# Output stage: quarter-row residual loads with prefetch, and row-tile finishing spread over the second half

A Trainium2 kernel in raw Bass for eight cores, reviewed for correctness before it was run.

## The reference

~~~python
import jax, jax.numpy as jnp
from jax import lax
import numpy as np
D_MODEL = 4096
BATCH = 1
SEQ = 8192
DEPTH = 1
HEAD_DIM = 128
N_Q_HEADS = D_MODEL // HEAD_DIM
N_KV_HEADS = max(N_Q_HEADS // 4, 1)
GROUP = N_Q_HEADS // N_KV_HEADS
ATTN_WIDTH = N_Q_HEADS * HEAD_DIM
KV_WIDTH = N_KV_HEADS * HEAD_DIM
WINDOW = 128
BLOCK = 128
ROPE_THETA = 500000.0
ROT_DIM = HEAD_DIM // 4
CONV_WIDTH = D_MODEL
CONV_K = 3
RMS_EPS = 1e-6
Q_END = ATTN_WIDTH
K_END = Q_END + KV_WIDTH
V_END = K_END + KV_WIDTH
AG_END = V_END + ATTN_WIDTH
CB_END = AG_END + CONV_WIDTH
CC_END = CB_END + CONV_WIDTH
CX_END = CC_END + CONV_WIDTH
CG_END = CX_END + CONV_WIDTH
MA_END = CG_END + D_MODEL
MB_END = MA_END + D_MODEL
IN_COLS = MB_END
kernel_name = "hybrid_gated_swa_shortconv_encoder"
def rms_norm(x, gain):
    x32 = x.astype(jnp.float32)
    y = x32 * lax.rsqrt(jnp.mean(x32 * x32, axis=-1, keepdims=True) + RMS_EPS)
    return (y * gain.astype(jnp.float32)).astype(x.dtype)
def partial_rotary(t, cos, sin):
    half = ROT_DIM // 2
    t32 = t[..., :ROT_DIM].astype(jnp.float32)
    t1, t2 = t32[..., :half], t32[..., half:]
    c, s = cos[None, :, None, :], sin[None, :, None, :]
    rot = jnp.concatenate([t1 * c - t2 * s, t2 * c + t1 * s], axis=-1).astype(t.dtype)
    return jnp.concatenate([rot, t[..., ROT_DIM:]], axis=-1)
def windowed_gqa_sink(q, k, v, sink):
    b, s = q.shape[0], q.shape[1]
    nb = s // BLOCK
    qb = q.reshape(b, nb, BLOCK, N_KV_HEADS, GROUP, HEAD_DIM)
    def band(t):
        tp = jnp.pad(t, ((0, 0), (BLOCK, BLOCK), (0, 0), (0, 0)))
        tp = tp.reshape(b, nb + 2, BLOCK, N_KV_HEADS, HEAD_DIM)
        return jnp.concatenate([tp[:, :-2], tp[:, 1:-1], tp[:, 2:]], axis=2)
    kb, vb = band(k), band(v)
    scale = HEAD_DIM ** -0.5
    scores = jnp.einsum('bnqhgd,bnkhd->bnhgqk', qb, kb,
                        preferred_element_type=jnp.float32) * scale
    blk = jnp.arange(nb)[:, None, None]
    qpos = blk * BLOCK + jnp.arange(BLOCK)[None, :, None]
    kpos = (blk - 1) * BLOCK + jnp.arange(3 * BLOCK)[None, None, :]
    valid = (jnp.abs(kpos - qpos) <= WINDOW) & (kpos >= 0) & (kpos < s)
    scores = jnp.where(valid[None, :, None, None], scores, -jnp.inf)
    sink_b = sink.astype(jnp.float32).reshape(N_KV_HEADS, GROUP)[None, None, :, :, None, None]
    m = jnp.maximum(jnp.max(scores, axis=-1, keepdims=True), sink_b)
    p = jnp.exp(scores - m)
    denom = jnp.sum(p, axis=-1, keepdims=True) + jnp.exp(sink_b - m)
    probs = (p / denom).astype(v.dtype)
    out = jnp.einsum('bnhgqk,bnkhd->bnqhgd', probs, vb)
    return out.reshape(b, s, ATTN_WIDTH)
def centred_short_conv(u, w, bias):
    up = jnp.pad(u, ((0, 0), (1, 1), (0, 0)))
    return up[:, :-2] * w[0] + up[:, 1:-1] * w[1] + up[:, 2:] * w[2] + bias
def setup_inputs(seed: int = 0) -> dict:
    key = jax.random.key(seed)
    ks = jax.random.split(key, 12)
    f32 = jnp.float32
    x = jax.random.normal(ks[0], (BATCH, SEQ, D_MODEL), f32)
    norm_pre = 1.0 + 0.05 * jax.random.normal(ks[1], (DEPTH, D_MODEL), f32)
    w_in = jax.random.normal(ks[2], (DEPTH, D_MODEL, IN_COLS), f32) * D_MODEL ** -0.5
    b_merge = 0.1 * jax.random.normal(ks[3], (DEPTH, 2 * D_MODEL), f32)
    attn_sink = 0.5 * jax.random.normal(ks[4], (DEPTH, N_Q_HEADS), f32)
    conv_w = jax.random.normal(ks[5], (DEPTH, CONV_K, CONV_WIDTH), f32) * CONV_K ** -0.5
    conv_b = 0.05 * jax.random.normal(ks[6], (DEPTH, CONV_WIDTH), f32)
    w_attn_out = jax.random.normal(ks[7], (DEPTH, ATTN_WIDTH, D_MODEL), f32) * ATTN_WIDTH ** -0.5
    w_conv_out = jax.random.normal(ks[8], (DEPTH, CONV_WIDTH, D_MODEL), f32) * CONV_WIDTH ** -0.5
    w_out = jax.random.normal(ks[9], (DEPTH, D_MODEL, D_MODEL), f32) * D_MODEL ** -0.5
    norm_post = 1.0 + 0.05 * jax.random.normal(ks[10], (DEPTH, D_MODEL), f32)
    return {"x": x, "norm_pre": norm_pre, "w_in": w_in, "b_merge": b_merge,
            "attn_sink": attn_sink, "conv_w": conv_w, "conv_b": conv_b,
            "w_attn_out": w_attn_out, "w_conv_out": w_conv_out, "w_out": w_out,
            "norm_post": norm_post}
def reference(x, norm_pre, w_in, b_merge, attn_sink, conv_w, conv_b,
              w_attn_out, w_conv_out, w_out, norm_post):
    b, s, _ = x.shape
    pos = jnp.arange(s, dtype=jnp.float32)
    inv_freq = ROPE_THETA ** (-jnp.arange(0, ROT_DIM, 2, dtype=jnp.float32) / ROT_DIM)
    ang = pos[:, None] * inv_freq[None, :]
    cos, sin = jnp.cos(ang), jnp.sin(ang)
    for l in range(DEPTH):
        h = rms_norm(x, norm_pre[l])
        p = h @ w_in[l]
        q = p[..., :Q_END].reshape(b, s, N_Q_HEADS, HEAD_DIM)
        k = p[..., Q_END:K_END].reshape(b, s, N_KV_HEADS, HEAD_DIM)
        v = p[..., K_END:V_END].reshape(b, s, N_KV_HEADS, HEAD_DIM)
        attn_gate = p[..., V_END:AG_END]
        conv_bg = p[..., AG_END:CB_END]
        conv_cg = p[..., CB_END:CC_END]
        conv_x = p[..., CC_END:CX_END]
        conv_gate = p[..., CX_END:CG_END]
        merge_logits = p[..., CG_END:MB_END] + b_merge[l]
        q = partial_rotary(q, cos.astype(jnp.float32), sin.astype(jnp.float32))
        k = partial_rotary(k, cos.astype(jnp.float32), sin.astype(jnp.float32))
        a = windowed_gqa_sink(q, k, v, attn_sink[l])
        y_a = (a * jax.nn.silu(attn_gate)) @ w_attn_out[l]
        c = centred_short_conv(conv_cg * conv_x, conv_w[l], conv_b[l])
        y_b = (conv_bg * c * jax.nn.silu(conv_gate)) @ w_conv_out[l]
        g = jax.nn.sigmoid(merge_logits)
        m = g[..., :D_MODEL] * y_a + g[..., D_MODEL:] * y_b
        o = m @ w_out[l]
        x = x + rms_norm(o, norm_post[l])
    return x
~~~

## The kernel before

This version passed the check below.

Parts that the change does not touch are left out, as marked.

~~~python
import numpy as np
import ml_dtypes
from contextlib import ExitStack
import concourse.bass as bass
import concourse.mybir as mybir
from concourse.bass_utils import run_bass_kernel_spmd
F32 = mybir.dt.float32
BF16 = mybir.dt.bfloat16
AF = mybir.ActivationFunctionType
ALU = mybir.AluOpType
AX = mybir.AxisListType
D = 4096
S = 8192
NCORES = 8
TOK = S // NCORES
EXT = TOK + 256
KC = D // 128
HD = 128
NQH = 32
NKVH = 8
EPS = 1e-6
SCALE = HD ** -0.5
NSLOT = 4
T_Q = 0
T_K = 32
T_V = 40
T_AG = 48
T_CB = 80
T_CC = 112
T_CX = 144
T_CG = 176
T_MA = 208
T_MB = 240
N_IN = 272
SB_CONST = 16512
SB_RING = SB_CONST + 6144
SB_X = SB_RING + NSLOT * 8192
SB_R = SB_X + KC * EXT * 2
SB_R2 = SB_R + KC * TOK * 2
SB_END = 229344
ENGS = ("pe", "act", "dve", "pool", "sp")
COMPUTE = ("pe", "act", "dve")
# ... lines 43 to 46 left out
class Ctx:
    def __init__(self, nc, es):
        self.nc = nc
        self.es = es
        self.esem = {e: Sem(es.enter_context(nc.semaphore("sq_" + e))) for e in COMPUTE}
        self.waited = {e: {} for e in ENGS}
        self.ops = {e: [] for e in ENGS}
    def new_sem(self, name):
        return Sem(self.es.enter_context(self.nc.semaphore(name)))
    def _waits(self, eng, waits):
        best = {}
        for t in waits:
# ... lines 59 to 61 left out
        for s, v in best.items():
            if self.waited[eng].get(s, 0) < v:
                self.waited[eng][s] = v
                out.append((s.h, v))
        return out
    def op(self, eng, fn, waits=(), signal=True):
        w = self._waits(eng, waits)
        inc = None
        ticket = None
# ... lines 71 to 76 left out
        return ticket
    def dma(self, eng, out, in_, dsem, waits=()):
        w = self._waits(eng, waits)
        dsem.count += 16
        self.ops[eng].append((lambda e: e.dma_start(out=out, in_=in_), w, (dsem.h, 16)))
        return (dsem, dsem.count)
    def wait_only(self, eng, waits):
        w = self._waits(eng, waits)
        if w:
            self.ops[eng].append((None, w, None))
# ... lines 87 to 115 left out
class Ring:
    def __init__(self, cx, slots):
        self.cx = cx
        self.slots = slots
        self.lds = {e: [cx.new_sem("wld_%s%d" % (e, i)) for i in range(len(slots))] for e in ("pool", "sp")}
        self.free = [None] * len(slots)
        self.n = 0
    def load(self, src, eng="pool", waits=()):
        i = self.n % len(self.slots)
        self.n += 1
        t = self.cx.dma(eng, self.slots[i][:], src, self.lds[eng][i], waits=[self.free[i]] + list(waits))
        return i, t
def fl(*ts):
# ... lines 129 to 135 left out
def build_nc():
    nc = bass.Bass("TRN2", target_bir_lowering=False)
    din = lambda name, shape, dt=F32: nc.dram_tensor(name, shape, dt, kind="ExternalInput").ap()
    x_ext = din("x_ext", [EXT, D])
    w_in = din("w_in", [N_IN, 128, D])
    w_a = din("w_a", [KC, 128, D])
# ... lines 142 to 146 left out
    convb_d = din("convb", [128, KC])
    gpost_d = din("gpost", [128, D])
    gprebc_d = din("gprebc", [128, D])
    identb_d = din("identb", [128, 128], BF16)
# ... lines 151 to 155 left out
    out_d = nc.dram_tensor("out", [TOK, D], F32, kind="ExternalOutput").ap()
    dscr = lambda name, shape, dt: nc.dram_tensor(name, shape, dt, kind="Internal").ap()
    ag_sp = dscr("ag_sp", [KC, 128, TOK], BF16)
    ma_sp = dscr("ma_sp", [KC, 128, TOK], F32)
    gb_sp = dscr("gb_sp", [KC, 128, TOK], F32)
    wo_bf = dscr("wo_bf", [KC, 128, D], BF16)
    with ExitStack() as es:
        cx = Ctx(nc, es)
        at = lambda name, shape, dt, off: nc.alloc_sbuf_tensor_at(name, shape, dt, offset=off)
        cur = [SB_CONST]
        def const(name, shape, dt):
            n = shape[1] * (4 if dt == F32 else 2)
            t = at(name, shape, dt, cur[0])
            cur[0] += (n + 31) // 32 * 32
            assert cur[0] <= SB_RING
            return t
        bm = const("bm_s", [128, 64], F32)
        sinkb = const("sink_s", [128, NQH], F32)
        esink = const("esink_s", [128, NQH], F32)
        convw = const("convw_s", [128, 3 * KC], F32)
        convb = const("convb_s", [128, KC], F32)
        identb = const("identb_s", [128, 128], BF16)
        onesb = const("onesb_s", [128, 128], BF16)
        masks = const("masks_s", [128, 512], BF16)
        rmat = const("rmat_s", [128, 128], F32)
        ssq = const("ssq_s", [128, 64], F32)
        rso = const("rso_s", [128, 32], F32)
        st = const("st_s", [128, 40], F32)
        def region(base):
            pos = [base]
            def take(name, shape, dt):
                n = (4 if dt == F32 else 2)
                for s_ in shape[1:]:
                    n *= s_
                t = at(name, shape, dt, pos[0])
                pos[0] += (n + 31) // 32 * 32
                assert pos[0] <= SB_END, name
                return t
            return take
        slots = [at("wr%d" % i, [128, D], BF16, SB_RING + i * 8192) for i in range(NSLOT)]
        ring = Ring(cx, slots)
        banks = [es.enter_context(nc.psum_tensor("bank%d" % i, [128, 512], F32)) for i in range(8)]
        bfree = [[] for _ in range(8)]
        csem = cx.new_sem("const")
        xsem = [cx.new_sem("xld%d" % i) for i in range(2)]
        gsem = cx.new_sem("gprel")
        gsem2 = cx.new_sem("gpostl")
        tsem = cx.new_sem("tabs")
        ksem = cx.new_sem("kswap")
        ldq = [cx.new_sem("ldq%d" % i) for i in range(8)]
        spl = [cx.new_sem("spl%d" % i) for i in range(2)]
        gbs = [cx.new_sem("gbs%d" % i) for i in range(2)]
        mas = [cx.new_sem("mas%d" % i) for i in range(2)]
        wsem = cx.new_sem("wocast")
        osem = [cx.new_sem("ost%d" % i) for i in range(8)]
        xrs = [cx.new_sem("xr%d" % i) for i in range(3)]
        hT = at("hT", [128, KC, EXT], BF16, SB_X)
        OWN2 = [(128, 512), (640, 512)]
        OWNL = [(0, 512), (512, 512)]
        PAIRS = [(0, 1), (2, 3), (4, 5), (6, 7)]
        rhs_h = lambda kc, tok0, n: hT[:, kc, tok0:tok0 + n]
        def proj(src, rhs_fn, chunks, inter=None, every=4, kc_waits=None):
            si, lt = ring.load(src)
            wt = ring.slots[si][:].rearrange("p (k c) -> p k c", c=128)
            ticket = None
            for kc in range(KC):
                for ci, (tok0, n, bi) in enumerate(chunks):
                    waits = []
                    if kc == 0:
                        waits = fl(lt, bfree[bi])
                    if kc_waits is not None and ci == 0 and kc in kc_waits:
                        waits = waits + list(kc_waits[kc])
                    lastm = kc == KC - 1 and ci == len(chunks) - 1
                    fn = (lambda e, o=banks[bi][:, 0:n], l=wt[:, kc, :], r=rhs_fn(kc, tok0, n), s=(kc == 0), p=(kc == KC - 1):
                          e.matmul(o, l, r, start=s, stop=p))
                    ticket = cx.op("pe", fn, waits=waits, signal=lastm)
                if inter is not None and kc % every == every - 1 and kc != KC - 1:
                    next(inter, None)
            ring.free[si] = ticket
            return ticket
        P = region(SB_R)
        xt = [P("xt%d" % i, [128, D], F32) for i in range(2)]
        hnb = [P("hnb%d" % i, [128, D], BF16) for i in range(2)]
        junk = P("junk0", [128, D], BF16)
        gbc = P("gbc", [128, D], F32)
        ct = None
        for (s_t, d_t) in [(bm, bm_d), (sinkb, sink_d), (convw, convw_d), (convb, convb_d), (identb, identb_d),
                           (onesb, onesb_d), (masks, masks_d), (rmat, rm_d)]:
            ct = cx.dma("sp", s_t[:], d_t, csem)
        tgb = cx.dma("sp", gbc[:], gprebc_d, gsem)
        xt_free = [None, None]
        hn_free = [None, None]
        bbf = [banks[i][:].bitcast(BF16) for i in range(8)]
        junk_free = None
        for t in range(10):
            b = t % 2
            lt = cx.dma("sp", xt[b][:], x_ext[t * 128:(t + 1) * 128, :], xsem[b], waits=fl(xt_free[b]))
            t_sq = cx.op("act", lambda e, b=b, t=t: e.activation(junk[:], xt[b][:], AF.Square, accum_out=st[:, t:t + 1]),
                         waits=fl(lt, junk_free))
            junk_free = t_sq
            t1 = cx.op("dve", lambda e, t=t: e.tensor_scalar(st[:, 10 + t:11 + t], st[:, t:t + 1], 1.0 / D, EPS,
                                                              ALU.mult, ALU.add), waits=[t_sq])
            t2 = cx.op("act", lambda e, t=t: e.activation(st[:, 20 + t:21 + t], st[:, 10 + t:11 + t], AF.Sqrt),
                       waits=[t1])
            t3 = cx.op("dve", lambda e, t=t: e.reciprocal(st[:, 30 + t:31 + t], st[:, 20 + t:21 + t]), waits=[t2])
            t4 = cx.op("dve", lambda e, b=b, t=t: e.scalar_tensor_tensor(
                hnb[b][:], xt[b][:], st[:, 30 + t:31 + t], gbc[:], ALU.mult, ALU.mult),
                waits=fl(t3, lt, tgb, hn_free[b]))
            xt_free[b] = [t4, t_sq]
            tp = None
            for g in range(4):
                bi = b * 4 + g
                for i in range(8):
                    kc = g * 8 + i
                    tp = cx.op("pe", lambda e, bi=bi, i=i, b=b, kc=kc: e.transpose(
                        bbf[bi][:, i * 128:(i + 1) * 128], hnb[b][:, kc * 128:(kc + 1) * 128], identb[:]),
                        waits=fl(t4, ct, bfree[bi]) if i == 0 else (), signal=(i == 7))
                src = bbf[bi][:, :].rearrange("p (k d) -> p k d", d=128)
                dst = hT[:, g * 8:(g + 1) * 8, t * 128:(t + 1) * 128]
                if g % 2 == 0:
                    ev = cx.op("act", lambda e, src=src, dst=dst: e.activation(dst, src, AF.Copy), waits=[tp])
                else:
                    ev = cx.op("dve", lambda e, src=src, dst=dst: e.tensor_copy(dst, src), waits=[tp])
                bfree[bi] = [ev]
            hn_free[b] = tp
        cx.wait_only("pe", fl(bfree))
        P = region(SB_R)
        kT = P("kT", [128, NKVH, EXT], BF16)
# ... lines 284 to 287 left out
        P = region(att_base)
# ... lines 289 to 293 left out
        fence = cx.done("pe", "act", "dve")
        tc1 = cx.dma("sp", cosT[:], cos_d, tsem, waits=fence)
        tc2 = cx.dma("sp", sinS[:], sin_d, tsem, waits=fence)
        cx.wait_only("act", cx.done("dve"))
        cx.wait_only("dve", cx.done("act"))
# ... lines 299 to 303 left out
        for ti in range(16):
# ... lines 305 to 311 left out
            if isk:
                for i, (tok0, n) in enumerate(CH3):
                    ea = cx.op("act", lambda e, g=g, i=i, tok0=tok0, n=n, bs=bs: e.activation(
                        kT[:, g, tok0:tok0 + n], banks[bs[i]][:, 0:n], AF.Copy), waits=[tk])
                    ed = cx.op("act", lambda e, i=i, tok0=tok0, n=n, bs=bs: e.activation(
                        k32[0:32, tok0:tok0 + n], banks[bs[i]][0:32, 0:n], AF.Copy), waits=fl(tk, k_post))
                    bfree[bs[i]] = [ed]
                d1 = cx.dma("sp", ksw[0:16, :], k32[16:32, :], ksem, waits=fl(ed, k_post))
                d2 = cx.dma("sp", ksw[16:32, :], k32[0:16, :], ksem, waits=fl(ed, k_post))
                o1 = cx.op("dve", lambda e: e.tensor_tensor(kt1[:], k32[:], cosT[:], ALU.mult),
                           waits=fl(ed, tc1, tc2, k_post))
# ... lines 323 to 326 left out
            else:
                vb = ti % 2
                for i, (tok0, n) in enumerate(CH3):
                    ea = cx.op("act", lambda e, vb=vb, i=i, tok0=tok0, n=n, bs=bs: e.activation(
                        vT_sb[vb][:, tok0:tok0 + n], banks[bs[i]][:, 0:n], AF.Copy), waits=fl(tk, vsb_free[vb]))
                    bfree[bs[i]] = [ea]
                def post(g=g, vb=vb, ea=ea):
                    for t in range(10):
                        bi = 6 + t // 5
                        tpt = cx.op("pe", lambda e, bi=bi, t=t, vb=vb: e.transpose(
                            bbf[bi][:, (t % 5) * 128:(t % 5 + 1) * 128], vT_sb[vb][:, t * 128:(t + 1) * 128], identb[:]),
                            waits=fl(ea, bfree[bi]) if t % 5 == 0 else (), signal=(t % 5 == 4))
                        if t % 5 == 4:
                            c1 = cx.op("dve", lambda e, g=g, bi=bi, t=t: e.tensor_copy(
                                vtok[:, t - 4:t + 1, g * 128:(g + 1) * 128],
                                bbf[bi][:, 0:640].rearrange("p (t d) -> p t d", d=128)), waits=[tpt])
                            bfree[bi] = [c1]
                    vsb_free[vb] = tpt
                pending = post
        pending()
        P = region(att_base)
# ... lines 348 to 355 left out
        agout = [P("agout%d" % i, [128, TOK], BF16) for i in range(2)]
        cx.wait_only("act", cx.done("dve", "pe"))
        cx.wait_only("dve", cx.done("act", "pe"))
        t_es = cx.op("act", lambda e: e.activation(esink[:], sinkb[:], AF.Exp), waits=[ct])
        A = (0, 1)
        B = (2, 3)
# ... lines 362 to 377 left out
        def attention(h):
# ... lines 379 to 382 left out
            for hf in range(2):
                tiles = list(range(4 * hf, 4 * hf + 6))
                info = {}
                def emit_S(t):
# ... lines 387 to 389 left out
                    N = (n_hi - n_lo + 1) * 128
# ... lines 391 to 404 left out
                    ts = cx.op("pe", lambda e, sb_=sb_, t=t, n_lo=n_lo, N=N: e.matmul(
                        sb_[:, 0:N], kT[:, g, t * 128:(t + 1) * 128], qT[hb][:, n_lo * 128:n_lo * 128 + N],
                        start=True, stop=True), waits=fl(q_ready[hb], s_free[si]), signal=(len(mlist) == 0))
                    for k_, (off, mi) in enumerate(mlist):
                        lastm = (k_ == len(mlist) - 1)
# ... lines 410 to 417 left out
                def emit_PV(t):
# ... lines 419 to 421 left out
                    cx.op("pe", lambda e, t=t, pi=pi, c0=c0, N=N, first=first: e.matmul(
                        banks[6][:, c0:c0 + N], vtok[:, t, g * 128:(g + 1) * 128], pT[pi][:, 0:N],
                        start=first, stop=True, skip_group_check=True),
                        waits=fl(te, acc_free if first else None), signal=False)
                    td = cx.op("pe", lambda e, pi=pi, c0=c0, N=N, first=first: e.matmul(
                        banks[7][:, c0:c0 + N], onesb[:], pT[pi][:, 0:N],
# ... lines 428 to 443 left out
                e4 = cx.op("dve", lambda e, hf=hf, hb=hb: e.tensor_tensor(
                    agout[hb][:, hf * 512:(hf + 1) * 512], agf[:], sg[hb][:, hf * 512:(hf + 1) * 512],
                    ALU.mult), waits=fl(e3, sg_ready[hb], ag_free[hb]))
                acc_free = [e3, e1]
                rden_free = e3
                agf_free = e4
            q_free[hb] = last_s
            sg_free[hb] = e4
            dsp = cx.dma("sp", ag_sp[h], agout[hb][:], spl[hb], waits=[e4])
            ag_free[hb] = dsp
            ag_spill.append(dsp)
        for h in range(NQH + 1):
            gen = attention(h - 1) if h >= 1 else None
            if h < NQH:
# ... lines 458 to 460 left out
                for i in range(2):
                    ea = cx.op("act", lambda e, hb=hb, i=i: e.activation(
                        qT[hb][:, i * 512:(i + 1) * 512], banks[A[i]][:, :], AF.Copy), waits=fl(tq, q_free[hb]))
                    ed = cx.op("act", lambda e, i=i: e.activation(
                        q32[:, i * 512:(i + 1) * 512], banks[A[i]][:, :], AF.Copy), waits=fl(tq, rot_free))
                def rot_hook(hb=hb, ea=ea, ed=ed):
                    nonlocal A_free, rot_free
                    for i in range(2):
                        tr = cx.op("pe", lambda e, i=i: e.matmul(
                            banks[A[i]][:, :], rmat[:], q32[:, i * 512:(i + 1) * 512], start=True, stop=True),
                            waits=fl(ea, ed, ct), signal=(i == 1))
                    for i in range(2):
                        ev = cx.op("act", lambda e, i=i: e.activation(
                            qsw[:, i * 512:(i + 1) * 512], banks[A[i]][0:32, :], AF.Copy), waits=fl(tr, rot_free))
                    o1 = cx.op("dve", lambda e: e.tensor_tensor(q32[0:32, :], q32[0:32, :], cosT[:, 128:128 + TOK],
                                                                ALU.mult), waits=fl(tr, ed, rot_free))
                    o2 = cx.op("dve", lambda e: e.tensor_tensor(qsw[:], qsw[:], sinS[:, 128:128 + TOK], ALU.mult),
                               waits=fl(ev, rot_free))
                    o3 = cx.op("dve", lambda e, hb=hb: e.tensor_tensor(qT[hb][0:32, :], q32[0:32, :], qsw[:], ALU.add),
                               waits=fl(o1, o2, ea, q_free[hb]))
# ... lines 481 to 501 left out
                for i in range(2):
                    a1 = cx.op("act", lambda e, i=i: e.activation(
                        sgt[:, i * 512:(i + 1) * 512], banks[B[i]][:, :], AF.Exp, scale=-1.0), waits=fl(tg, sgt_free))
                    a2 = cx.op("act", lambda e, i=i: e.activation(
                        sgt[:, i * 512:(i + 1) * 512], sgt[:, i * 512:(i + 1) * 512], AF.Ln, bias=1.0), waits=[a1])
                    ea = cx.op("act", lambda e, i=i: e.activation(
                        sgt[:, i * 512:(i + 1) * 512], sgt[:, i * 512:(i + 1) * 512], AF.Exp, scale=-1.0), waits=[a2])
                    eb = cx.op("dve", lambda e, hb=hb, i=i: e.tensor_tensor(
                        sg[hb][:, i * 512:(i + 1) * 512], banks[B[i]][:, :], sgt[:, i * 512:(i + 1) * 512],
                        ALU.mult), waits=fl(ea, sg_free[hb]))
                sgt_free = eb
                B_free = [ea, eb]
# ... lines 514 to 526 left out
        P = region(SB_R)
# ... lines 528 to 551 left out
        def emit_YA(j):
            pa = pair()
            tY = proj(w_a[j], rhs_ag, [(tok0, n, pa[i]) for i, (tok0, n) in enumerate(OWNL)],
                      kc_waits=({q * 4: [lds[q]] for q in range(8)} if j == 0 else None))
            for i in range(2):
                vm = cx.op("dve", lambda e, i=i, j=j, pa=pa: e.tensor_tensor(
                    mst[j % 2][:, i * 512:(i + 1) * 512], banks[pa[i]][:, :], gA[j % 2][:, i * 512:(i + 1) * 512],
                    ALU.mult), waits=fl(tY, gA_ready[j % 2], mst_free[j % 2]))
                bfree[pa[i]] = [vm]
            gA_free[j % 2] = vm
            dsp = cx.dma("sp", ma_sp[j], mst[j % 2][:], spl[j % 2], waits=[vm])
            mst_free[j % 2] = dsp
            ma_spill.append(dsp)
# ... lines 565 to 571 left out
        P = region(SB_R2)
# ... lines 573 to 581 left out
        PA = (0, 1, 2)
        PB = (3, 4, 5)
# ... lines 584 to 588 left out
        for c in range(KC):
# ... lines 590 to 603 left out
            v1 = cx.op("dve", lambda e, c=c: e.scalar_tensor_tensor(c0t[:], u[:, 0:1024], convw[:, c:c + 1], c0t[:],
                                                                     ALU.mult, ALU.add), waits=fl(a0, ed))
            v2 = cx.op("dve", lambda e, c=c: e.scalar_tensor_tensor(c2t[:], u[:, 2:1026],
                                                                     convw[:, 2 * KC + c:2 * KC + c + 1], c0t[:],
                                                                     ALU.mult, ALU.add), waits=fl(v1, tB_free))
            u_free = v2
            tBk = proj(w_in[T_CB + c], rhs_h, [(tok0, n, PA[i]) for i, (tok0, n) in enumerate(OWN2)])
            for i in range(2):
                vb = cx.op("dve", lambda e, i=i: e.tensor_tensor(tB[:, i * 512:(i + 1) * 512], banks[PA[i]][:, :],
                                                                 c2t[:, i * 512:(i + 1) * 512], ALU.mult),
                           waits=fl(tBk, v2, tB_free))
                bfree[PA[i]] = [vb]
            c2_free = vb
            tG = proj(w_in[T_CG + c], rhs_h, [(tok0, n, PB[i]) for i, (tok0, n) in enumerate(OWN2)])
            for i in range(2):
                eg = cx.op("act", lambda e, i=i: e.activation(sgc[:, i * 512:(i + 1) * 512], banks[PB[i]][:, :],
                                                               AF.Silu), waits=fl(tG, tB_free))
                bfree[PB[i]] = [eg]
            tB_free = cx.op("dve", lambda e, c=c: e.tensor_tensor(cbT[:, c, :], tB[:], sgc[:], ALU.mult),
                            waits=fl(eg, vb))
            wo_cast = cx.dma("pool", wo_bf[c], w_o[c], wsem)
        cb_done = tB_free
        P = region(SB_R2)
        gst = [P("gst%d" % i, [128, TOK], F32) for i in range(2)]
        gld = [P("gld%d" % i, [128, TOK], F32) for i in range(2)]
        cx.wait_only("act", cx.done("dve"))
        gst_free = [None, None]
        gb_spill = []
        for j in range(KC):
            pb = pair()
            tL = proj(w_in[T_MB + j], rhs_h, [(tok0, n, pb[i]) for i, (tok0, n) in enumerate(OWN2)])
            for i in range(2):
                ea = cx.op("act", lambda e, i=i, j=j, pb=pb: e.activation(
                    gst[j % 2][:, i * 512:(i + 1) * 512], banks[pb[i]][:, :], AF.Sigmoid, bias=bm[:, 32 + j:33 + j]),
                    waits=fl(tL, gst_free[j % 2]))
                bfree[pb[i]] = [ea]
            gst_free[j % 2] = cx.dma("sp", gb_sp[j], gst[j % 2][:], spl[j % 2], waits=[ea])
            gb_spill.append(gst_free[j % 2])
        h_done = tL
        P = region(SB_X)
        mT = [P("mT%d" % i, [128, KC, 512], BF16) for i in range(2)]
        mld = [P("mld%d" % i, [128, TOK], F32) for i in range(2)]
        tYb = P("tYb", [128, TOK], F32)
        rhs_cb = lambda kc, tok0, n: cbT[:, kc, tok0:tok0 + n]
        gld_free = [cb_done, cb_done]
        mld_free = [h_done, h_done]
        tYb_free = None
        m_done = None
        for j in range(KC):
            jb = j % 2
            pa = pair()
            lg = cx.dma("sp", gld[jb][:], gb_sp[j], gbs[jb], waits=fl(gb_spill[j], gld_free[jb]))
            lm = cx.dma("sp", mld[jb][:], ma_sp[j], mas[jb], waits=fl(ma_spill[j], mld_free[jb]))
            tY = proj(w_b[j], rhs_cb, [(tok0, n, pa[i]) for i, (tok0, n) in enumerate(OWNL)],
                      kc_waits={0: [cb_done]} if j == 0 else None)
            for i in range(2):
                vm = cx.op("dve", lambda e, i=i, jb=jb, pa=pa: e.tensor_tensor(
                    tYb[:, i * 512:(i + 1) * 512], banks[pa[i]][:, :], gld[jb][:, i * 512:(i + 1) * 512],
                    ALU.mult), waits=fl(tY, lg, tYb_free))
                bfree[pa[i]] = [vm]
            gld_free[jb] = vm
            for i in range(2):
                m_done = cx.op("dve", lambda e, i=i, j=j, jb=jb: e.tensor_tensor(
                    mT[i][:, j, :], tYb[:, i * 512:(i + 1) * 512], mld[jb][:, i * 512:(i + 1) * 512], ALU.add),
                    waits=fl(vm, lm))
            tYb_free = m_done
            mld_free[jb] = m_done
        P = region(SB_R)
        oA = [P("oA%d" % i, [128, D], F32) for i in range(4)]
        xr = [P("xr%d" % i, [128, 2048], F32) for i in range(3)]
        oB = [at("oB%d" % i, [128, D], F32, SB_X + i * 16384) for i in range(2)]
        gpost = at("gpost_s", [128, D], F32, SB_X + KC * TOK * 2)
        ojunk = at("ojunk", [128, 512], BF16, SB_END - 1056)
        cb_read = cx.done("pe")
        tgp = cx.dma("pool", gpost[:], gpost_d, gsem2, waits=fl(m_done))
        cx.wait_only("sp", [wo_cast])
        xr_free = [fl(gld_free, gb_spill[-2:])] * 3
        junk_t = None
        nx = [0]
        store_done = [None] * 8
        stores = []
        o_tile = oA + oB + oA[:2]
        piece = {}
        for half in range(2):
            for c in range(8):
                base = 4 * (np_[0] % 2)
                np_[0] += 1
                stagger = half == 1 and c == 7
                sl = []
                for q in range(4):
                    sl.append(ring.load(wo_bf[c * 4 + q], eng="sp"))
                ft = [None] * 4
                def mm(t, kc):
                    si, lt = sl[kc // 8]
                    wt = ring.slots[si][:].rearrange("p (k n) -> p k n", n=512)
                    waits = []
                    if kc % 8 == 0:
                        waits = [lt]
                    if kc == 0:
                        waits = waits + fl(bfree[base + t], m_done)
                    fn = (lambda e, o=banks[base + t][:, :], l=mT[half][:, kc, t * 128:(t + 1) * 128], r=wt[:, kc % 8, :],
                          s=(kc == 0), p=(kc == KC - 1): e.matmul(o, l, r, start=s, stop=p))
                    lastw = kc % 8 == 7 and t == 3
                    tk = cx.op("pe", fn, waits=waits, signal=(lastw or kc == KC - 1))
                    if lastw:
                        ring.free[si] = tk
                    if kc == KC - 1:
                        ft[t] = tk
                def evac(t):
                    nonlocal junk_t
                    tt = half * 4 + t
                    sq = cx.op("act", lambda e, b=base + t, tt=tt, c=c: e.activation(
                        ojunk[:], banks[b][:], AF.Square, accum_out=ssq[:, tt * 8 + c:tt * 8 + c + 1]),
                        waits=fl(ft[t], junk_t))
                    junk_t = sq
                    w = []
                    if c == 0:
                        w = {0: cb_read, 1: [ft[3]]}[half] if t < 2 or half == 0 else fl(store_done[tt - 6])
                    cp = cx.op("dve", lambda e, b=base + t, tt=tt, c=c: e.tensor_tensor(
                        o_tile[tt][:, c * 512:(c + 1) * 512], banks[b][:], gpost[:, c * 512:(c + 1) * 512], ALU.mult),
                        waits=fl(sq, tgp, w))
                    bfree[base + t] = [cp]
                    return sq, cp
                def finish(tt, sq, cp, eng, npc):
                    r1 = cx.op("dve", lambda e, tt=tt: e.reduce_sum(rso[:, tt:tt + 1], ssq[:, tt * 8:tt * 8 + 8], AX.X),
                               waits=[sq])
                    r2 = cx.op("dve", lambda e, tt=tt: e.tensor_scalar(rso[:, 8 + tt:9 + tt], rso[:, tt:tt + 1], 1.0 / D,
                                                                        EPS, ALU.mult, ALU.add), waits=[r1])
                    r3 = cx.op("act", lambda e, tt=tt: e.activation(rso[:, 16 + tt:17 + tt], rso[:, 8 + tt:9 + tt],
                                                                     AF.Sqrt), waits=[r2])
                    r4 = cx.op("dve", lambda e, tt=tt: e.reciprocal(rso[:, 24 + tt:25 + tt], rso[:, 16 + tt:17 + tt]),
                               waits=[r3])
                    n = 2048 // npc
                    for hp in range(2):
                        bi, lx = xload[tt * 2 + hp]
                        for s_ in range(npc):
                            a = hp * 2048 + s_ * n
                            v = cx.op("dve", lambda e, tt=tt, bi=bi, a=a, hp=hp, n=n: e.scalar_tensor_tensor(
                                o_tile[tt][:, a:a + n], o_tile[tt][:, a:a + n], rso[:, 24 + tt:25 + tt],
                                xr[bi][:, a - hp * 2048:a - hp * 2048 + n], ALU.mult, ALU.add), waits=fl(r4, lx, cp))
                            sd = cx.dma(eng, out_d[tt * 128:(tt + 1) * 128, a:a + n], o_tile[tt][:, a:a + n],
                                        osem[tt], waits=[v])
                        xr_free[bi] = [v]
                    store_done[tt] = sd
                    stores.append(sd)
                def load_x(tt):
                    for hp in range(2):
                        bi = nx[0] % 3
                        nx[0] += 1
                        lx = cx.dma("pool", xr[bi][:], x_ext[(tt + 1) * 128:(tt + 2) * 128, hp * 2048:(hp + 1) * 2048],
                                    xrs[bi], waits=fl(xr_free[bi]))
                        xload[tt * 2 + hp] = (bi, lx)
                xload = piece
                if stagger:
                    for t in range(4):
                        for kc in range(KC):
                            mm(t, kc)
                        sq, cp = evac(t)
                        load_x(4 + t)
                        finish(4 + t, sq, cp, "sp", 2)
                else:
                    for kc in range(KC):
                        for t in range(4):
                            mm(t, kc)
                    ev = [evac(t) for t in range(4)]
                    if half == 0 and c == 7:
                        for t in range(4):
                            load_x(t)
                            finish(t, ev[t][0], ev[t][1], "pool", 1)
        cx.wait_only("sp", stores)
        cx.wait_only("pool", stores)
        cx.run()
        return nc
def _tiles(w, n):
    r, c = w.shape
    return np.ascontiguousarray(w.reshape(r // 128, 128, c // n, n).transpose(2, 1, 0, 3)).reshape(c // n, 128, r // 128 * n)
def _host_prep(x, norm_pre, w_in, b_merge, attn_sink, conv_w, conv_b, w_attn_out, w_conv_out, w_out, norm_post):
    f32 = np.float32
    x2 = np.asarray(x, f32).reshape(S, D)
    w_in2 = _tiles(np.asarray(w_in, f32).reshape(D, -1), 128)
    w_a2 = _tiles(np.asarray(w_attn_out, f32).reshape(D, D), 128)
    w_b2 = _tiles(np.asarray(w_conv_out, f32).reshape(D, D), 128)
    w_o2 = np.ascontiguousarray(np.asarray(w_out, f32).reshape(4, 8, 128, 8, 512).transpose(3, 0, 2, 1, 4)).reshape(KC, 128, D)
    bm = np.ascontiguousarray(np.asarray(b_merge, f32).reshape(64, 128).T)
    sinkb = np.ascontiguousarray(np.broadcast_to(np.asarray(attn_sink, f32).reshape(1, NQH), (128, NQH)))
    cw = np.asarray(conv_w, f32).reshape(3, KC, 128)
    convw = np.ascontiguousarray(cw.transpose(2, 0, 1).reshape(128, 3 * KC))
    convb = np.ascontiguousarray(np.asarray(conv_b, f32).reshape(KC, 128).T)
    gpost = np.ascontiguousarray(np.broadcast_to(np.asarray(norm_post, f32).reshape(1, D), (128, D)))
    gprebc = np.ascontiguousarray(np.broadcast_to(np.asarray(norm_pre, f32).reshape(1, D), (128, D)))
    identb = np.eye(128, dtype=f32).astype(ml_dtypes.bfloat16)
    onesb = np.ones((128, 128), dtype=f32).astype(ml_dtypes.bfloat16)
    jj = np.arange(128)[:, None]
    ii = np.arange(128)[None, :]
    NEG = np.float32(-30000.0)
    mL = np.where(jj >= ii, np.float32(0.0), NEG).astype(f32)
    mR = np.where(jj <= ii, np.float32(0.0), NEG).astype(f32)
    full = np.full((128, 128), NEG, f32)
    rmat = np.zeros((128, 128), f32)
    for p in range(16):
        rmat[p + 16, p] = 1.0
        rmat[p, p + 16] = 1.0
    rot = 32
    inv_freq = (np.float32(500000.0) ** (-np.arange(0, rot, 2, dtype=f32) / np.float32(rot))).astype(f32)
    xpad = np.zeros((S + 256, D), f32)
    xpad[128:128 + S] = x2
    in_maps = []
    for c in range(NCORES):
        pos = (np.arange(EXT, dtype=np.int64) + c * TOK - 128)
        posf = np.clip(pos, 0, S - 1).astype(f32)
        ang = (posf[:, None] * inv_freq[None, :]).astype(f32)
        cosv = np.cos(ang).astype(f32).T
        sinv = np.sin(ang).astype(f32).T
        cosT = np.ascontiguousarray(np.concatenate([cosv, cosv], axis=0))
        sinS = np.ascontiguousarray(np.concatenate([-sinv, sinv], axis=0))
        masks = np.concatenate([full if c == 0 else mL, mL, mR, full if c == NCORES - 1 else mR], axis=1)
        in_maps.append({
            "x_ext": np.ascontiguousarray(xpad[c * TOK:c * TOK + EXT]),
            "w_in": w_in2, "w_a": w_a2, "w_b": w_b2, "w_o": w_o2,
            "bm": bm, "sinkb": sinkb, "convw": convw, "convb": convb, "gpost": gpost, "gprebc": gprebc,
            "identb": identb, "onesb": onesb,
            "masks": np.ascontiguousarray(masks).astype(ml_dtypes.bfloat16),
            "cosT": cosT, "sinT": sinS, "rmat": rmat,
        })
    return in_maps
def kernel(x, norm_pre, w_in, b_merge, attn_sink, conv_w, conv_b, w_attn_out, w_conv_out, w_out, norm_post):
    in_maps = _host_prep(x, norm_pre, w_in, b_merge, attn_sink, conv_w, conv_b, w_attn_out, w_conv_out, w_out,
# ... lines 831 to 833 left out
    outs = [np.asarray(r["out"], dtype=np.float32) for r in res.results]
    return np.concatenate(outs, axis=0).reshape(1, S, D)
~~~

## The change

The final projection stage should no longer bunch its residual loads and row finishing at the half boundary and at the tail. Residual `x` now moves in 1024-column pieces through six small buffers. The first six pieces are prefetched during the first half's `c == 6`. Tiles 2 and 3 are finished during the first trips of the second half, and once they are stored their `oA` space holds the residual of tiles 4 and 5. The last tiles should then find nearly all of their residual already on chip.

~~~diff
--- before.py
+++ after.py
@@ -207,9 +207,9 @@
         gbs = [cx.new_sem("gbs%d" % i) for i in range(2)]
         mas = [cx.new_sem("mas%d" % i) for i in range(2)]
         wsem = cx.new_sem("wocast")
         osem = [cx.new_sem("ost%d" % i) for i in range(8)]
-        xrs = [cx.new_sem("xr%d" % i) for i in range(3)]
+        xrs = [cx.new_sem("xr%d" % i) for i in range(8)]
         hT = at("hT", [128, KC, EXT], BF16, SB_X)
         OWN2 = [(128, 512), (640, 512)]
         OWNL = [(0, 512), (512, 512)]
         PAIRS = [(0, 1), (2, 3), (4, 5), (6, 7)]
@@ -669,108 +669,127 @@
             tYb_free = m_done
             mld_free[jb] = m_done
         P = region(SB_R)
         oA = [P("oA%d" % i, [128, D], F32) for i in range(4)]
-        xr = [P("xr%d" % i, [128, 2048], F32) for i in range(3)]
+        xr = [P("xr%d" % i, [128, 1024], F32) for i in range(6)]
         oB = [at("oB%d" % i, [128, D], F32, SB_X + i * 16384) for i in range(2)]
         gpost = at("gpost_s", [128, D], F32, SB_X + KC * TOK * 2)
         ojunk = at("ojunk", [128, 512], BF16, SB_END - 1056)
         cb_read = cx.done("pe")
         tgp = cx.dma("pool", gpost[:], gpost_d, gsem2, waits=fl(m_done))
         cx.wait_only("sp", [wo_cast])
-        xr_free = [fl(gld_free, gb_spill[-2:])] * 3
+        o_tile = oA + oB + oA[:2]
+        xbuf = {}
+        for tt in (0, 1, 2, 3, 6, 7):
+            for p in range(4):
+                n = len(xbuf)
+                xbuf[tt, p] = (xr[n % 6][:], n % 6)
+        for tt in (4, 5):
+            for p in range(4):
+                xbuf[tt, p] = (oA[tt - 2][:, p * 1024:(p + 1) * 1024], 6 + (tt - 4))
+        xb_free = [fl(gld_free, gb_spill[-2:])] * 6 + [None] * 2
+        xload = {}
         junk_t = None
-        nx = [0]
         store_done = [None] * 8
         stores = []
-        o_tile = oA + oB + oA[:2]
-        piece = {}
+        last_mm = [None] * 8
+        ev = {}
+        def load_x(tt, p):
+            buf, bi = xbuf[tt, p]
+            w = fl(xb_free[bi]) if bi < 6 else fl(store_done[tt - 2])
+            xload[tt, p] = cx.dma("pool", buf, x_ext[(tt + 1) * 128:(tt + 2) * 128, p * 1024:(p + 1) * 1024], xrs[bi],
+                                  waits=w)
+        def load_w(c):
+            return [ring.load(wo_bf[c * 4 + q], eng="sp") for q in range(4)]
+        def mm(half, base, sl, t, kc):
+            si, lt = sl[kc // 8]
+            wt = ring.slots[si][:].rearrange("p (k n) -> p k n", n=512)
+            waits = [lt] if kc % 8 == 0 else []
+            if kc == 0:
+                waits = waits + fl(bfree[base + t], m_done)
+            fn = (lambda e, o=banks[base + t][:, :], l=mT[half][:, kc, t * 128:(t + 1) * 128], r=wt[:, kc % 8, :],
+                  s=(kc == 0), p=(kc == KC - 1): e.matmul(o, l, r, start=s, stop=p))
+            freed = kc % 8 == 7 and t == 3
+            tk = cx.op("pe", fn, waits=waits, signal=(freed or kc == KC - 1))
+            if freed:
+                ring.free[si] = tk
+            if kc == KC - 1:
+                last_mm[half * 4 + t] = tk
+        def evac(base, tt, c):
+            nonlocal junk_t
+            b = base + tt % 4
+            sq = cx.op("act", lambda e, b=b, tt=tt, c=c: e.activation(
+                ojunk[:], banks[b][:], AF.Square, accum_out=ssq[:, tt * 8 + c:tt * 8 + c + 1]),
+                waits=fl(last_mm[tt], junk_t))
+            junk_t = sq
+            w = []
+            if c == 0:
+                if tt < 4:
+                    w = cb_read
+                elif tt < 6:
+                    w = [last_mm[3]]
+                else:
+                    w = fl(store_done[tt - 6])
+            cp = cx.op("dve", lambda e, b=b, tt=tt, c=c: e.tensor_tensor(
+                o_tile[tt][:, c * 512:(c + 1) * 512], banks[b][:], gpost[:, c * 512:(c + 1) * 512], ALU.mult),
+                waits=fl(sq, tgp, w))
+            bfree[b] = [cp]
+            ev[tt] = (sq, cp)
+        def finish(tt, eng, after=()):
+            sq, cp = ev[tt]
+            r1 = cx.op("dve", lambda e, tt=tt: e.reduce_sum(rso[:, tt:tt + 1], ssq[:, tt * 8:tt * 8 + 8], AX.X),
+                       waits=[sq])
+            r2 = cx.op("dve", lambda e, tt=tt: e.tensor_scalar(rso[:, 8 + tt:9 + tt], rso[:, tt:tt + 1], 1.0 / D,
+                                                                EPS, ALU.mult, ALU.add), waits=[r1])
+            r3 = cx.op("act", lambda e, tt=tt: e.activation(rso[:, 16 + tt:17 + tt], rso[:, 8 + tt:9 + tt], AF.Sqrt),
+                       waits=[r2])
+            r4 = cx.op("dve", lambda e, tt=tt: e.reciprocal(rso[:, 24 + tt:25 + tt], rso[:, 16 + tt:17 + tt]),
+                       waits=[r3])
+            for p in range(4):
+                buf, bi = xbuf[tt, p]
+                a = p * 1024
+                v = cx.op("dve", lambda e, tt=tt, buf=buf, a=a: e.scalar_tensor_tensor(
+                    o_tile[tt][:, a:a + 1024], o_tile[tt][:, a:a + 1024], rso[:, 24 + tt:25 + tt], buf,
+                    ALU.mult, ALU.add), waits=fl(r4, xload[tt, p], cp))
+                if bi < 6:
+                    xb_free[bi] = [v]
+                sd = cx.dma(eng, out_d[tt * 128:(tt + 1) * 128, a:a + 1024], o_tile[tt][:, a:a + 1024], osem[tt],
+                            waits=[v])
+                if p < len(after):
+                    load_x(*after[p])
+            store_done[tt] = sd
+            stores.append(sd)
         for half in range(2):
             for c in range(8):
                 base = 4 * (np_[0] % 2)
                 np_[0] += 1
-                stagger = half == 1 and c == 7
-                sl = []
-                for q in range(4):
-                    sl.append(ring.load(wo_bf[c * 4 + q], eng="sp"))
-                ft = [None] * 4
-                def mm(t, kc):
-                    si, lt = sl[kc // 8]
-                    wt = ring.slots[si][:].rearrange("p (k n) -> p k n", n=512)
-                    waits = []
-                    if kc % 8 == 0:
-                        waits = [lt]
-                    if kc == 0:
-                        waits = waits + fl(bfree[base + t], m_done)
-                    fn = (lambda e, o=banks[base + t][:, :], l=mT[half][:, kc, t * 128:(t + 1) * 128], r=wt[:, kc % 8, :],
-                          s=(kc == 0), p=(kc == KC - 1): e.matmul(o, l, r, start=s, stop=p))
-                    lastw = kc % 8 == 7 and t == 3
-                    tk = cx.op("pe", fn, waits=waits, signal=(lastw or kc == KC - 1))
-                    if lastw:
-                        ring.free[si] = tk
-                    if kc == KC - 1:
-                        ft[t] = tk
-                def evac(t):
-                    nonlocal junk_t
-                    tt = half * 4 + t
-                    sq = cx.op("act", lambda e, b=base + t, tt=tt, c=c: e.activation(
-                        ojunk[:], banks[b][:], AF.Square, accum_out=ssq[:, tt * 8 + c:tt * 8 + c + 1]),
-                        waits=fl(ft[t], junk_t))
-                    junk_t = sq
-                    w = []
-                    if c == 0:
-                        w = {0: cb_read, 1: [ft[3]]}[half] if t < 2 or half == 0 else fl(store_done[tt - 6])
-                    cp = cx.op("dve", lambda e, b=base + t, tt=tt, c=c: e.tensor_tensor(
-                        o_tile[tt][:, c * 512:(c + 1) * 512], banks[b][:], gpost[:, c * 512:(c + 1) * 512], ALU.mult),
-                        waits=fl(sq, tgp, w))
-                    bfree[base + t] = [cp]
-                    return sq, cp
-                def finish(tt, sq, cp, eng, npc):
-                    r1 = cx.op("dve", lambda e, tt=tt: e.reduce_sum(rso[:, tt:tt + 1], ssq[:, tt * 8:tt * 8 + 8], AX.X),
-                               waits=[sq])
-                    r2 = cx.op("dve", lambda e, tt=tt: e.tensor_scalar(rso[:, 8 + tt:9 + tt], rso[:, tt:tt + 1], 1.0 / D,
-                                                                        EPS, ALU.mult, ALU.add), waits=[r1])
-                    r3 = cx.op("act", lambda e, tt=tt: e.activation(rso[:, 16 + tt:17 + tt], rso[:, 8 + tt:9 + tt],
-                                                                     AF.Sqrt), waits=[r2])
-                    r4 = cx.op("dve", lambda e, tt=tt: e.reciprocal(rso[:, 24 + tt:25 + tt], rso[:, 16 + tt:17 + tt]),
-                               waits=[r3])
-                    n = 2048 // npc
-                    for hp in range(2):
-                        bi, lx = xload[tt * 2 + hp]
-                        for s_ in range(npc):
-                            a = hp * 2048 + s_ * n
-                            v = cx.op("dve", lambda e, tt=tt, bi=bi, a=a, hp=hp, n=n: e.scalar_tensor_tensor(
-                                o_tile[tt][:, a:a + n], o_tile[tt][:, a:a + n], rso[:, 24 + tt:25 + tt],
-                                xr[bi][:, a - hp * 2048:a - hp * 2048 + n], ALU.mult, ALU.add), waits=fl(r4, lx, cp))
-                            sd = cx.dma(eng, out_d[tt * 128:(tt + 1) * 128, a:a + n], o_tile[tt][:, a:a + n],
-                                        osem[tt], waits=[v])
-                        xr_free[bi] = [v]
-                    store_done[tt] = sd
-                    stores.append(sd)
-                def load_x(tt):
-                    for hp in range(2):
-                        bi = nx[0] % 3
-                        nx[0] += 1
-                        lx = cx.dma("pool", xr[bi][:], x_ext[(tt + 1) * 128:(tt + 2) * 128, hp * 2048:(hp + 1) * 2048],
-                                    xrs[bi], waits=fl(xr_free[bi]))
-                        xload[tt * 2 + hp] = (bi, lx)
-                xload = piece
-                if stagger:
+                sl = load_w(c)
+                if half == 0 and c == 6:
+                    for p in range(6):
+                        load_x(p // 4, p % 4)
+                if half == 1 and c == 7:
                     for t in range(4):
                         for kc in range(KC):
-                            mm(t, kc)
-                        sq, cp = evac(t)
-                        load_x(4 + t)
-                        finish(4 + t, sq, cp, "sp", 2)
-                else:
-                    for kc in range(KC):
-                        for t in range(4):
-                            mm(t, kc)
-                    ev = [evac(t) for t in range(4)]
-                    if half == 0 and c == 7:
-                        for t in range(4):
-                            load_x(t)
-                            finish(t, ev[t][0], ev[t][1], "pool", 1)
+                            mm(half, base, sl, t, kc)
+                        evac(base, 4 + t, c)
+                        finish(4 + t, "sp", [(7, 2), (7, 3)] if t == 2 else ())
+                    continue
+                for kc in range(KC):
+                    for t in range(4):
+                        mm(half, base, sl, t, kc)
+                for t in range(4):
+                    evac(base, half * 4 + t, c)
+                if half == 0 and c == 7:
+                    finish(0, "pool", [(1, 2), (1, 3), (2, 0), (2, 1)])
+                    finish(1, "pool", [(2, 2), (2, 3), (3, 0), (3, 1)])
+                if half == 1 and c == 0:
+                    finish(2, "pool", [(3, 2), (3, 3), (6, 0), (6, 1)])
+                if half == 1 and c == 1:
+                    finish(3, "pool", [(6, 2), (6, 3), (7, 0), (7, 1)])
+                if half == 1 and c == 2:
+                    for tt in (4, 5):
+                        for p in range(4):
+                            load_x(tt, p)
         cx.wait_only("sp", stores)
         cx.wait_only("pool", stores)
         cx.run()
         return nc
~~~

## The check

The check is the build for the chip, then a run in the instruction-level simulator with its race detector on. The run must end, and the outputs must be finite and agree with the reference within bounds. The ways it can end:

A. it passes
B. a data race: two accesses to the same memory (SBUF, PSUM or DRAM) that nothing orders, a PSUM bank conflict among them
C. a semaphore race: a wait that different increments can meet, or an increment or clear that is not ordered with a wait and can change what the wait sees
D. deadlock or hang: instructions wait on each other for ever, whether the build finds the cycle, the simulator stops, or the run times out
E. NaN or inf turns up in an output or on the way
F. wrong values: finite, but they differ from the reference by more than the check allows
G. a read of memory that was never written or still holds another tile's data, or an access out of bounds
H. the build refuses the kernel: no space, an operand or instruction that the hardware rules do not allow, or a check of the builder such as low-precision accumulation
I. the chip stops the program with an error

## The review, before the run

**Space.** `xr` is now 6 × 4096 = 24576 bytes, the same total as 3 × 8192. It runs from 202880 to 227456, below `ojunk` at 228288. The initial `xb_free` carries the same `gld_free` and `gb_spill[-2:]` tickets as before. Safe.

**xr rotation.** Buffer indices by tile:
- tile 0: 0,1,2,3
- tile 1: 4,5,0,1
- tile 2: 2,3,4,5
- tile 3: 0,1,2,3
- tile 6: 4,5,0,1
- tile 7: 2,3,4,5

Each entry in an `after` list reuses the buffer just consumed. For example, `(1, 2)` follows `(0, 0)` on buffer 0, `(6, 0)` follows `(2, 2)` on buffer 4, and `(7, 2)` follows `(6, 0)` on buffer 4. `xb_free[bi] = [v]` is set before `load_x(*after[p])`, so each load waits for the right reader. On `xrs[0..5]` each increment of 16 follows a reader that waited for the previous one, so those counts are unambiguous.

**oA and oB reuse.** Tiles 6 and 7 overwrite `oA[0]` and `oA[1]` after `store_done[0]` and `store_done[1]`. Tiles 4 and 5 write `oB` over `mT[0]` after `last_mm[3]`. At that point it is the final matmul of half 0, and PE runs in order. Loads into `oA[2]` and `oA[3]` wait for `store_done[2]` and `store_done[3]`, set on trips 0 and 1, before the loads on trip 2. Each is count 64 on an `osem` with exactly four stores, so all four must have landed. Safe.

**Deadlock.** Pool's stores and loads wait for DVE work traced earlier. DVE's `evac(6)` and `evac(7)` wait for stores whose Pool predecessors need only `finish(0)` and `finish(1)`. The late `(7, 2)` and `(7, 3)` loads wait for tile 6's first two DVE pieces. No cycle found.

**PSUM.** `cp` waits for `sq`, `bfree[b] = [cp]` gates the next matmul, and deferred finishing touches no bank. Ring slots are freed by the `t == 3` matmul, as before.

**Numerics and indices.** The `ssq` and `rso` columns are per tile. `ev[2]` and `ev[3]` still hold the half 0 `c == 7` tickets when used. Column pieces and `x_ext` rows are in range.

**xrs[6] and xrs[7].** This is the least trustworthy place. `xbuf[tt, p] = (oA[tt - 2][:, p * 1024:(p + 1) * 1024], 6 + (tt - 4))` gives all four pieces of tile 4 the semaphore `xrs[6]`, and all four of tile 5 `xrs[7]`.

On half 1, `c == 2`, `load_x` issues the four loads back to back on Pool. Each waits only for `fl(store_done[tt - 2])`, so nothing makes load 1 wait for load 0. The recorded tickets are 16, 32, 48 and 64.

In `finish(4, ...)`, DVE uses them one at a time: `waits=fl(r4, xload[tt, p], cp)`. Piece 0 waits for `xrs[6] >= 16` while four unordered DMAs can each add 16. Completions of pieces 1 to 3, or partial increments from several transfers, can meet it before piece 0 has landed. Counts 32 and 48 have the same flaw; only 64 is unambiguous.

The Trainium skill's page "DMA: Bandwidth & Descriptors" states that sharing a queue does not order DMA completion, and that two in-flight DMAs sharing a semaphore can satisfy a wait early. It advises one semaphore per in-flight slot.

The five trips before `finish(4)` make the loads finish early in practice, so values would probably be right. That delay is not an ordering edge. The visible older code stays clear of this: for example, `csem`, `wsem` and `osem` are waited on only at their final count, and each `xsem` belongs to one buffer whose transfers are serialized. Waiting for 64 before piece 0, or one semaphore per piece, would close it.

What remains open is whether the detector treats same-queue DMAs as completing in order. If it does, the kernel passes. It might also report the unordered read of `oA[2]` as a data race.

Chances: A 21%, B 7%, C 66%, D 2%, E 0.5%, F 1.5%, G 1%, H 0.5%, I 0.5%.

Forecast: C

## The result

The version failed with a semaphore race.

~~~text
SemaphoreRace: DVE (I-34690) waits for semaphore $147 xr6 >= 16, which can be met by Pool (I-35507) (incremented it to 16) and also by Pool (I-35510) (incremented it to 64): on hardware the wait may pass after either.
~~~

## The repair

A later version passed the same check. Against the failing version:

~~~diff
--- before.py
+++ after.py
@@ -680,30 +680,29 @@
         o_tile = oA + oB + oA[:2]
         xbuf = {}
         for tt in (0, 1, 2, 3, 6, 7):
             for p in range(4):
                 n = len(xbuf)
                 xbuf[tt, p] = (xr[n % 6][:], n % 6)
         for tt in (4, 5):
             for p in range(4):
                 xbuf[tt, p] = (oA[tt - 2][:, p * 1024:(p + 1) * 1024], 6 + (tt - 4))
-        xb_free = [fl(gld_free, gb_spill[-2:])] * 6 + [None] * 2
+        xb_free = [fl(gld_free, gb_spill[-2:])] * 6
         xload = {}
         junk_t = None
         store_done = [None] * 8
         stores = []
         last_mm = [None] * 8
         ev = {}
         def load_x(tt, p):
             buf, bi = xbuf[tt, p]
-            w = fl(xb_free[bi]) if bi < 6 else fl(store_done[tt - 2])
             xload[tt, p] = cx.dma("pool", buf, x_ext[(tt + 1) * 128:(tt + 2) * 128, p * 1024:(p + 1) * 1024], xrs[bi],
-                                  waits=w)
+                                  waits=fl(xb_free[bi]))
         def load_w(c):
             return [ring.load(wo_bf[c * 4 + q], eng="sp") for q in range(4)]
         def mm(half, base, sl, t, kc):
             si, lt = sl[kc // 8]
             wt = ring.slots[si][:].rearrange("p (k n) -> p k n", n=512)
             waits = [lt] if kc % 8 == 0 else []
             if kc == 0:
                 waits = waits + fl(bfree[base + t], m_done)
             fn = (lambda e, o=banks[base + t][:, :], l=mT[half][:, kc, t * 128:(t + 1) * 128], r=wt[:, kc % 8, :],
@@ -781,20 +780,22 @@
                 if half == 0 and c == 7:
                     finish(0, "pool", [(1, 2), (1, 3), (2, 0), (2, 1)])
                     finish(1, "pool", [(2, 2), (2, 3), (3, 0), (3, 1)])
                 if half == 1 and c == 0:
                     finish(2, "pool", [(3, 2), (3, 3), (6, 0), (6, 1)])
                 if half == 1 and c == 1:
                     finish(3, "pool", [(6, 2), (6, 3), (7, 0), (7, 1)])
                 if half == 1 and c == 2:
                     for tt in (4, 5):
+                        lx = cx.dma("pool", oA[tt - 2][:], x_ext[(tt + 1) * 128:(tt + 2) * 128, :], xrs[2 + tt],
+                                    waits=fl(store_done[tt - 2]))
                         for p in range(4):
-                            load_x(tt, p)
+                            xload[tt, p] = lx
         cx.wait_only("sp", stores)
         cx.wait_only("pool", stores)
         cx.run()
         return nc
 def _tiles(w, n):
     r, c = w.shape
     return np.ascontiguousarray(w.reshape(r // 128, 128, c // n, n).transpose(2, 1, 0, 3)).reshape(c // n, 128, r // 128 * n)
 def _host_prep(x, norm_pre, w_in, b_merge, attn_sink, conv_w, conv_b, w_attn_out, w_conv_out, w_out, norm_post):
     f32 = np.float32
~~~

## Which parts matter

Each of these was run through the same check:

- only the part of the repair at lines 689 to 689 (from `xb_free = [fl(gld_free, gb_spill[-2:])] * 6 + [None] * 2`) of the failing version: failed with a semaphore race, as before
- only the part of the repair at lines 698 to 700 (from `w = fl(xb_free[bi]) if bi < 6 else fl(store_done[tt - 2])`) of the failing version: failed with a semaphore race, as before
- only the part of the repair at lines 790 to 791 (from `for p in range(4):`) of the failing version: passed the check

## Why

**The fault.** The rewrite gives each of tiles 4 and 5 a single semaphore for four loads:

`xbuf[tt, p] = (oA[tt - 2][:, p * 1024:(p + 1) * 1024], 6 + (tt - 4))`

For `tt = 4` the index is 6 for every `p`, and for `tt = 5` it is 7. `load_x` passes `xrs[bi]` to `cx.dma`, which adds 16 to the count and returns that count as the ticket. No other load uses `xrs[6]`, so `xload[4, 0]` to `xload[4, 3]` are its tickets 16, 32, 48 and 64.

In half 1 at `c == 2`, Pool issues the four tile 4 loads one after another. Each waits only for `fl(store_done[tt - 2])`. Nothing makes a later load wait for an earlier one to land, so all four can be in flight together.

In half 1 at `c == 7`, `finish(4, ...)` has DVE use the tickets one at a time: `waits=fl(r4, xload[tt, p], cp)`. For `p = 0` that is `xr6 >= 16`, the wait in the message. Only `xload[4, 0]` carries that value, so the waiter is the first `scalar_tensor_tensor` of `finish(4)`.

The message says the wait can be met by the increment to 16 and also by the increment to 64. By the count above these are pieces 0 and 3. Since all four can be in flight together, a value of 16 does not say which piece has landed. The waits at 32 and 48 have the same defect, and 64 is safe because it needs every increment.

`xrs[0]` to `xrs[5]` do not share the defect. Each serves one buffer, and `xb_free[bi] = [v]` holds the next load until a reader that waited for the previous load is done.

**The repair.** The part at lines 790 to 791 passes alone, so it decides. It replaces the four loads of a tile with one DMA into the whole of `oA[tt - 2]`, on `xrs[2 + tt]`. For `tt` 4 and 5 these are the same two semaphores, 6 and 7. All four entries of `xload` for the tile hold that one ticket, at 16.

Each semaphore now has a single DMA behind it, so 16 means that the whole 2 MiB tile has landed. `waits=fl(store_done[tt - 2])` stays on the new load, so the earlier stores from that `oA` tile still finish first. This is a cure: the ambiguous increments are gone, not hidden. Piece 0 now waits for the full tile, as it would have with a wait for 64 on the old loads.

**What is unrelated.** The parts at line 689 and at lines 698 to 700 each fail alone with the same race. They remove the two `None` entries, which no load reads, and the `if bi < 6` choice in `load_x`, which is dead once tiles 4 and 5 no longer pass through it.

**Not settled.** The message names only `xr6`; `xr7` follows the same pattern, but no run changes one without the other. Nothing shows a wrong value. Keeping four loads with one semaphore each, or waiting for 64 before piece 0, should also close it (not run).

## On a chip

The hazard is real on the chip: the skill page "DMA: Bandwidth & Descriptors" states that two in-flight DMAs sharing a semaphore can satisfy a wait before the earlier one has fully landed, with stale reads observed on trn2. DVE could then add old bytes of `oA[2]` or `oA[3]` as the residual. By the code four whole trips, `c` 3 to 6, lie between the loads and their use, so harm is probably rare, but no timing or chip run is shown.

## The review in hindsight

The review was right. The deciding step was counting the loads per semaphore, not only per buffer. It read the tuple in `xbuf` as four pieces on `xrs[6]`, listed the tickets 16, 32, 48 and 64, noted that each load "waits only for `fl(store_done[tt - 2])`", and set this against the separate wait per piece in `finish`. That is the message's own arithmetic, down to the wait at 16. It also checked `xrs[0..5]` by the same test and correctly cleared them.

Two remarks remain. "The five trips before `finish(4)`" counts `c == 2`, whose loads wait for no matmul of that trip; in the order of the code, four whole trips, `c` 3 to 6, and then the first tile of `c == 7` come after them. The 21% for a pass rested on the doubt whether the detector treats same-queue DMAs as completing in order. The run shows that it does not for these Pool loads.

## What to carry to other kernels

When one large DMA is cut into pieces, list every DMA on each semaphore and ask whether the next can be issued before the previous one has been waited for. If several can be in flight, a wait for less than the total of those issued does not say which have landed; where the pieces are used one by one, look for a semaphore per piece. Issuing the pieces from one engine's queue does not order their completions. A reuse wait that all the pieces share, such as one on the earlier stores, orders the loads against the past but not against each other.
